# A change to a kernel

A Trainium2 kernel in Tile for eight cores. Each change is traced through the code before it is run; then its result is given, and at the end why.

## The inputs

From the reference program:

~~~python
D_MODEL = 1024
BATCH = 1
SEQ = 1024
DEPTH = 2
GRID_W = 64
CTX_LEN = 256
N_MIXERS = 2
D_RNN = 1024
RG_HEADS = 8
RG_BLOCK = D_RNN // RG_HEADS
RG_CONV = 4
RG_C = 8.0
POOL_WINDOWS = (2, 4, 8, 16)
N_POOL_GROUPS = len(POOL_WINDOWS)
POOL_GROUP = D_MODEL // N_POOL_GROUPS
D_FF = 3 * D_MODEL
FFN_CONV = 3
N_MOD = 6
N_RG_LAYERS = (DEPTH + 1) // 2
N_POOL_LAYERS = DEPTH // 2
EPS = 1e-6
kernel_name = "hybrid_rglru_pool_dit_trunk"
_drawn_inputs = setup_float32
def setup_float32(seed: int = 0) -> dict:
    key = jax.random.key(0)
    ks = iter(jax.random.split(key, 32))
    f32 = jnp.float32
    def nrm(shape, scale):
        return jax.random.normal(next(ks), shape, f32) * scale
    a0 = jax.random.uniform(next(ks), (N_RG_LAYERS, 2, D_RNN), f32, 0.9, 0.999)
    return {
        "x": nrm((BATCH, SEQ, D_MODEL), 1.0),
        "c": nrm((BATCH, D_MODEL), 1.0),
        "ctx": nrm((BATCH, CTX_LEN, D_MODEL), 1.0),
        "c_ctx": nrm((D_MODEL,), 1.0),
        "ada_w": nrm((DEPTH, D_MODEL, N_MOD * D_MODEL), 0.5 * D_MODEL ** -0.5),
        "ada_b": nrm((DEPTH, N_MOD * D_MODEL), 0.01),
        "norm_pre_mix": 1.0 + nrm((DEPTH, D_MODEL), 0.05),
        "norm_post_mix": 1.0 + nrm((DEPTH, D_MODEL), 0.05),
        "norm_pre_ffn": 1.0 + nrm((DEPTH, D_MODEL), 0.05),
        "norm_post_ffn": 1.0 + nrm((DEPTH, D_MODEL), 0.05),
        "rg_w_in": nrm((N_RG_LAYERS, D_MODEL, 2 * D_RNN), D_MODEL ** -0.5),
        "rg_conv_w": nrm((N_RG_LAYERS, RG_CONV, D_RNN), RG_CONV ** -0.5),
        "rg_conv_b": nrm((N_RG_LAYERS, D_RNN), 0.01),
        "rg_gate_a_w": nrm((N_RG_LAYERS, 2, RG_HEADS, RG_BLOCK, RG_BLOCK), RG_BLOCK ** -0.5),
        "rg_gate_a_b": nrm((N_RG_LAYERS, 2, D_RNN), 0.01),
        "rg_gate_x_w": nrm((N_RG_LAYERS, 2, RG_HEADS, RG_BLOCK, RG_BLOCK), RG_BLOCK ** -0.5),
        "rg_gate_x_b": nrm((N_RG_LAYERS, 2, D_RNN), 0.01),
        "rg_lambda": jnp.log(a0) - jnp.log1p(-a0),
        "rg_w_out": nrm((N_RG_LAYERS, D_RNN, D_MODEL), D_RNN ** -0.5),
        "pool_w": nrm((N_POOL_LAYERS, N_POOL_GROUPS, POOL_GROUP, POOL_GROUP), POOL_GROUP ** -0.5),
        "pool_b": nrm((N_POOL_LAYERS, D_MODEL), 0.01),
        "pool_scale": 1.0 + nrm((N_POOL_LAYERS, D_MODEL), 0.1),
        "ffn_w_up": nrm((DEPTH, D_MODEL, 2 * D_FF), D_MODEL ** -0.5),
        "ffn_conv_w": nrm((DEPTH, FFN_CONV, D_FF), FFN_CONV ** -0.5),
        "ffn_conv_b": nrm((DEPTH, D_FF), 0.01),
        "ffn_w_down": nrm((DEPTH, D_FF, D_MODEL), D_FF ** -0.5),
    }
def setup_float32(seed=0):
    import zlib
    import numpy as np
    out = dict(_drawn_inputs(seed))
    spreads = {}
    factors = {'ctx': 4.244,
     'norm_post_mix': 2.679,
     'norm_post_ffn': 2.917,
     'rg_conv_b': 6.093,
     'rg_gate_a_b': 39.289,
     'rg_gate_x_b': 23.543,
     'pool_b': 8.0,
     'ffn_conv_b': 8.0}
    for name, (base, spread) in spreads.items():
        noise = np.random.default_rng([zlib.crc32(name.encode()), seed]).standard_normal(out[name].shape)
        drawn = base * np.exp(spread * noise) if base else spread * noise
        out[name] = __import__('jax').numpy.asarray(drawn.astype(out[name].dtype))
    for name, factor in factors.items():
        out[name] = (out[name] * factor).astype(out[name].dtype)
    return out
def setup_inputs():
    return {k: jnp.asarray(v).astype(jnp.bfloat16) for k, v in setup_float32(0).items()}
~~~

## The kernel

This version passes the check below. Parts that the changes do not touch are left out, as marked.

~~~python
import numpy as np
import concourse.bass as bass
import concourse.tile as tile
from concourse import mybir
from concourse.libnrt import PhysicalAddress, get_dma_mask_from_physical, logical_to_physical_core_id
F32 = mybir.dt.float32
BF = mybir.dt.bfloat16
A = mybir.ActivationFunctionType
OP = mybir.AluOpType
ET = mybir.EngineType
GROUPS = [list(range(8))]
EPS = 1e-6
LNEXP = "natural_log_exp_and_others"
S8 = ("core_a", "core_b", "hbm")
CUT = ((0, 24), (24, 72), (72, 128))
PIECE = ((0, 80), (80, 128))
def input_shard_spec():
    return {
        "x": (None, S8, None),
        "ctx": (None, S8, None),
        "rg_conv_w": (None, None, S8),
        "rg_conv_b": (None, S8),
# ... lines 23 to 34 left out
        def band(n):
            t = np.arange(n)
            lo, hi = np.clip(t - w // 2, 0, n), np.clip(t + w // 2, 0, n)
            s = np.arange(n)[:, None]
            return ((s >= lo[None]) & (s < hi[None])).astype(np.float32), (hi - lo).astype(np.float32)
        br, cr = band(16)
        bc, cc = band(64)
# ... lines 42 to 47 left out
def kernel(tc, ins, outs):
# ... lines 49 to 51 left out
    ins = {k: t[tuple(slice(None) for _ in t.shape)] for k, t in ins.items()}
# ... lines 53 to 58 left out
    pid = nc.sync.partition_id()
    with tc.sbuf_pool(name="persist", bufs=1) as P:
        with tc.manual_schedule(engines={ET.PE, ET.Activation, ET.DVE, ET.Pool, ET.SP}):
            body(tc, nc, ins, out, tabs, pid, P)
def body(tc, nc, ins, out, tabs, pid, P):
    v, act, pe, gp, sp = nc.vector, nc.scalar, nc.tensor, nc.gpsimd, nc.sync
    def after(d, on):
        tc.add_manual_dep(
            d.ins, on.ins.name,
            mybir.DependencyInfo(mybir.DependencyClass.Sync, mybir.DependencyReason.DATA),
            reason="order")
        return d
    def pt(shape, dt, name, **kw):
        return P.tile(shape, dt, name=name, **kw)
    class Exchange:
        def __init__(self, outs_):
            self.outs = outs_
            self.cm = tc.collective(replica_groups=GROUPS, shared_outs=outs_, sems=len(outs_))
        def __enter__(self):
            self.cc = self.cm.__enter__()
            return self
        def __exit__(self, *a):
            return self.cm.__exit__(*a)
        def send(self, i, mine, **kw):
            n = self.cc.remote_dma_broadcast_einops(self.outs[i], mine, remote_sem=self.cc.sems[i], **kw)
            self.cc.wait_inc(self.cc.sems[i], n, acquire=[self.outs[i]])
    GATHER = dict(repeat="R p f -> S p R f")
    A2A = dict(rearrange="R p (S f) -> S p R f")
    ident = pt([128, 128], BF, "ident")
    ones_f = pt([128, 128], F32, "ones_f")
    ones_s = pt([128, 128], BF, "ones_s")
# ... lines 90 to 92 left out
    r0 = pt([16, 128], BF, "r0")
    ra_ = pt([112, 128], BF, "ra_")
    rs_ = pt([11, 128], BF, "rs_")
    rb_ = pt([72, 128], BF, "rb_")
    x_in = pt([128, 1024], BF, "x_in")
    ctx_in = pt([128, 1024], BF, "ctx_in", tag="x2")[0:32, :]
    ada0v = ins["ada_w"][0].rearrange("(k p) n -> p k n", p=128)
    ada1v = ins["ada_w"][1].rearrange("(k p) n -> p k n", p=128)
# ... lines 101 to 103 left out
    adaB = arenaA[:, 2048:6144].rearrange("p (k n) -> p k n", k=8)
    ada1 = pt([128, 8192], BF, "arenaB", tag="wd1")[:, 0:6144].rearrange("p (k n) -> p k n", k=8)
    arenaC = pt([128, 8192], BF, "arenaC", tag="wd2")
    def carve(o, shape):
        n = int(np.prod(shape[1:]))
        t = arenaC[:, o:o + n]
        return t.rearrange("p (k n) -> p k n", k=shape[1]) if len(shape) == 3 else t
    winr = carve(0, [128, 8, 128])
    wing = carve(1024, [128, 8, 128])
    wlr = carve(2048, [128, 8, 128])
    wlg = carve(3072, [128, 8, 128])
    wc = carve(4096, [128, 8, 128])
    gw = pt([128, 4, 128], BF, "gw")
    sp.dma_start(out=x_in[:], in_=ins["x"][0])
    sp.dma_start(out=r0[0:8, :], in_=ins["c"][0].rearrange("(a b) -> a b", b=128))
    sp.dma_start(out=r0[8:16, :], in_=ins["c_ctx"].rearrange("(a b) -> a b", b=128))
    sp.dma_start(out=ra_[0:16, :], in_=ins["norm_pre_mix"].rearrange("l (a b) -> (l a) b", b=128))
    sp.dma_start(out=ra_[16:112, :], in_=ins["ada_b"].rearrange("l (a b) -> (l a) b", b=128))
    sp.dma_start(out=ctx_in, in_=ins["ctx"][0])
    sp.dma_start(out=adaA, in_=ada0v[:, :, bass.ds(pid * 256, 256)])
    sp.dma_start(out=winr, in_=wiv[:, :, bass.ds(pid * 128 + 1024, 128)])
    for o, n, src in (
            (0, 4, ins["rg_conv_w"][0]),
            (4, 1, ins["rg_conv_b"]),
            (5, 2, ins["rg_gate_a_b"][0]),
            (7, 2, ins["rg_gate_x_b"][0]),
            (9, 2, ins["rg_lambda"][0])):
        sp.dma_start(out=rs_[o:o + n, :], in_=src)
    gp.memset(ident[:], 0.0)
    gp.affine_select(out=ident[:], in_=ident[:], compare_op=OP.not_equal, fill=1.0, base=0,
                     pattern=[[-1, 128]], channel_multiplier=1)
    v.memset(mhalf[:], -0.5)
    v.memset(epsc[:], EPS)
    v.memset(ones_f[:], 1.0)
    v.memset(ones_s[:], 1.0)
    wz = pt([128, 512], BF, "wz")
    v.memset(wz[:], 0.0)
    act.activation(junk[:], epsc[:], A.Tanh)
    parA = pt([128, 112], F32, "parA")
    parS = pt([128, 11], F32, "parS")
    parB = pt([128, 72], F32, "parB")
    sil = pt([128, 16], BF, "sil")
# ... lines 146 to 148 left out
    xhat = pt([128, 1024], BF, "xhat")
    xT = [pt([128, 8, b - a], BF, f"xT{c}") for c, (a, b) in enumerate(CUT)]
    xall = [pt([128, 8, 8, b - a], BF, f"xall{c}") for c, (a, b) in enumerate(CUT)]
    resT = pt([128, 8, 128], BF, "resT")
    x1T = pt([128, 8, 128], BF, "x1T")
    x1 = pt([128, 1024], BF, "x1")
    x2 = None
    wup = [pt([128, 8, 1024], BF, "wup0", tag="wup0")[:, :, 0:768], pt([128, 8, 768], BF, "wup1")]
    w_out = pt([128, 8, 1024], BF, "w_out", tag="big16")
    gya = pt([128, 8, 128], BF, "gya")
    mod0 = pt([128, 48, 2], F32, "mod0")
    mod1 = pt([128, 48], F32, "mod1")
    def small(name, n=1, p=128):
        return pt([p, n], F32, name)
    def by_core(t, c):
        return t.rearrange("p (r t) -> p r t", r=8)[:, :, CUT[c][0]:CUT[c][1]]
    def cols(ps, c):
        return ps[:, 0:8 * (CUT[c][1] - CUT[c][0])]
    def cols_r(ps, c):
        return cols(ps, c).rearrange("p (r i) -> p r i", r=8)
    def halves(t):
        return [t[:, 0:512], t[:, 512:1024]]
    def adab(l, o, n):
        return parA[:, 16 + 48 * l + o:16 + 48 * l + o + n]
    def mcols(l, j):
        return mod0[:, 8 * j:8 * j + 8, 0] if l == 0 else mod1[:, 8 * j:8 * j + 8]
    def pool_rstd(parts, n, name):
        m = small(name + "_m", p=n)
        v.tensor_scalar(m[:], parts[0], parts[1], EPS, OP.add, OP.add)
        r = small(name + "_r", p=n)
        gp.tensor_tensor(r[:], m[:], mhalf[0:n, :], OP.pow)
        return r
    def prefetch(func):
        act.activation(junk[:], epsc[:], func)
    def warm(n, ps, on=None):
        for i in range(n):
            m = pe.matmul(ps[:, 0:512], lhsT=ones_s[:], rhs=wz[:], start=True, stop=True)
            if i == 0 and on is not None:
                after(m, on)
    def make_row(name, gate, gain, eng):
        gc = small(name + "_c", 8)
        eng.tensor_tensor(gc[:], gate, gain, OP.mult)
# ... lines 191 to 195 left out
        def spread(h, ps_of):
            ps[h] = ps_of(f"{name}_p{h}")
            pe.matmul(ps[h][:], lhsT=ones_f[:], rhs=d[:, 4 * h:4 * h + 4, :], start=True, stop=True)
        def finish(h):
            act.copy(row[:, 512 * h:512 * h + 512], ps[h][:])
        return row, spread, finish
    def load_up(l, gate):
        wv = ins["ffn_w_up"][l].rearrange("(k p) n -> p k n", p=128)
        for j in range(2):
            for q in range(2):
                d = sp.dma_start(out=wup[l][:, 4 * q:4 * q + 4, 384 * j:384 * j + 384],
                                 in_=wv[:, 4 * q:4 * q + 4, bass.ds(pid * 384 + 3072 * j, 384)])
                after(d, gate)
    def down_pieces(l):
        wv = ins["ffn_w_down"][l].rearrange("(r m p) n -> m p r n", r=8, m=3)
        ts = [pt([128, 8, 1024], BF, f"wd{l}{m}", tag=f"wd{m}") for m in range(3)]
        todo = [(m, q) for m in range(3) for q in range(4)]
        def load(n, gate):
            for _ in range(min(n, len(todo))):
                m, q = todo.pop(0)
                after(sp.dma_start(out=ts[m][:, 2 * q:2 * q + 2, :], in_=wv[m][:, 2 * q:2 * q + 2, :]), gate)
        return ts, load
    def shift_col(l):
        sh = pt([128, 8], BF, f"shf{l}")
        gp.tensor_copy(sh[:], mcols(l, 3))
        return sh
    def up_bias(l, sh, ps):
        for m in range(6):
            for k in range(8):
                pe.matmul(ps[:, m:m + 1], lhsT=wup[l][:, k, 128 * m:128 * m + 128], rhs=sh[:, k:k + 1],
                          start=(k == 0), stop=(k == 7))
        b = small(f"upb{l}", 6)
        return b, lambda eng: (eng.copy if eng is act else eng.tensor_copy)(b[:], ps[:, 0:6])
    def up_fold(l, on_act):
        af = small(f"af{l}", 8)
        v.scalar_tensor_tensor(af[:], mcols(l, 4), 1.0, parB[:, 16 + 8 * l:24 + 8 * l], OP.add, OP.mult)
        for k in range(8):
            w = wup[l][:, k, :]
            if k in on_act:
                act.activation(w, w, A.Copy, scale=af[:, k:k + 1])
            else:
                v.tensor_scalar(w, w, af[:, k:k + 1], None, OP.mult)
    with tc.sbuf_pool(name="rg", bufs=1) as B, tc.psum_pool(name="smps", bufs=2) as SM:
        def bt(shape, dt, name, **kw):
            return B.tile(shape, dt, name=name, **kw)
        def sm(shape, dt, name):
            return SM.tile(shape, dt, name=name, tag="sm")
        flat = lambda t: t[:].rearrange("p r k i -> p r (k i)")
        gA = bt([128, 8, 4], F32, "gA")
        call = bt([128, 8, 8, 32], BF, "call")
        ex = Exchange([gA[:]] + [flat(xall[c]) for c in range(3)] + [flat(call)])
        ex.__enter__()
        p0 = sm([128, 16], BF, "p0")
        pe.transpose(p0[:], r0[:], ident[0:16, 0:16])
        th0 = bt([128, 16], F32, "th0")
        s0 = [small(f"x0s{h}") for h in range(2)]
        act.activation(sq[:], x_in[:, 0:512], A.Square, scale=1.0 / 32.0, accum_out=s0[0][:])
        sqd = bt([128, 512], BF, "sqd")
        v.scalar_tensor_tensor(sqd[:], x_in[:, 512:1024], 1.0 / 1024.0, x_in[:, 512:1024], OP.mult, OP.mult,
                               accum_out=s0[1][:])
        act.activation(th0[:], p0[:], A.Tanh, scale=0.5)
        rx = pool_rstd([s0[0][:], s0[1][:]], 128, "x0")
        th1 = bt([128, 16], F32, "th1")
        v.tensor_scalar(th1[:], th0[:], 0.5, 0.5, OP.mult, OP.add)
        v.tensor_tensor(sil[:], th1[:], p0[:], OP.mult)
        zpool = tc.psum_pool(name="zps", bufs=1)
        Z = zpool.__enter__()
        def zt(name, n=512):
            return Z.tile([128, 512], F32, name=name)[:, 0:n]
        v.tensor_scalar(xhat[:, 0:512], x_in[:, 0:512], rx[:], None, OP.mult)
        act.activation(xhat[:, 512:1024], x_in[:, 512:1024], A.Copy, scale=rx[:])
        xp = sm([128, 8, 128], BF, "xp")
        for fb in range(8):
            pe.transpose(xp[:, fb, :], xhat[:, 128 * fb:128 * fb + 128], ident[:])
        v.tensor_copy(xT[2][:], xp[:, :, slice(*CUT[2])])
        mps = sm([128, 2, 2], F32, "mpsA")
        for i in range(2):
            for k in range(8):
                pe.matmul(mps[:, i, :], lhsT=adaA[:, k, 128 * i:128 * i + 128], rhs=silv[:, k, :],
                          start=(k == 0), stop=(k == 7))
        mA = bt([128, 4], F32, "mA")
        v.tensor_copy(mA[:], mps[:].rearrange("p i s -> p (i s)"))
        act.copy(xT[1][:], xp[:, :, slice(*CUT[1])])
        v.tensor_copy(xT[0][:], xp[:, :, slice(*CUT[0])])
        ex.send(0, mA[:], **GATHER)
        for c in (2, 1, 0):
            ex.send(1 + c, xT[c][:].rearrange("p k i -> p (k i)"), **GATHER)
        sc0 = [small(f"c0s{h}", p=32) for h in range(2)]
        for h in range(2):
            act.activation((sq, sqb)[h][0:32, :], ctx_in[:, 512 * h:512 * h + 512], A.Square, scale=1.0 / 32.0,
                           accum_out=sc0[h][:])
        rcx = pool_rstd([sc0[0][:], sc0[1][:]], 32, "c0")
        p1 = sm([128, 112], BF, "p1")
        wps = zt("wps")
        pe.transpose(p1[:], ra_[:], ident[0:112, 0:112])
        v.tensor_copy(parA[:], p1[:])
        warm(6, wps)
        spl = bt([128, 2], F32, "spl")
        rl = bt([128, 1027], BF, "rl")
        rc = bt([128, 259], BF, "rc")
        v.tensor_tensor(mod0[:, 0:16, :], gA[:].rearrange("p r (i s) -> p (r i) s", s=2),
                        adab(0, 0, 16).unsqueeze(2).to_broadcast([128, 16, 2]), OP.add)
        acol = bt([128, 2, 8], F32, "acol")
        shb = bt([128, 2, 8], BF, "shb")
        v.scalar_tensor_tensor(acol[:, 0], mod0[:, 8:16, 0], 1.0, parA[:, 0:8], OP.add, OP.mult)
        for k in range(8):
            v.tensor_scalar(wlr[:, k, :], winr[:, k, :], acol[:, 0, k:k + 1], None, OP.mult)
        for s in range(2):
            v.tensor_copy(shb[:, s], mod0[:, 0:8, s])
        chat = bt([32, 1024], BF, "chat")
        v.tensor_scalar(chat[:], ctx_in[:], rcx[:], None, OP.mult)
        v.scalar_tensor_tensor(acol[:, 1], mod0[:, 8:16, 1], 1.0, parA[:, 0:8], OP.add, OP.mult)
        cps = sm([128, 8, 32], BF, "cps")
        cT = bt([128, 8, 32], BF, "cT")
        recA = zt("recA")
        rec = [recA, zt("rec1"), zt("rec2"), recA[:, 256:512]]
        rlv = rl[:, 2:1026]
        pb = sm([128, 4], F32, "pb")
        zb = bt([128, 4], F32, "zb")
        def z_mm(c):
            for k in range(8):
                z = pe.matmul(cols(rec[c], c), lhsT=wlr[:, k, :], rhs=xall[c][:, :, k, :],
                              start=(k == 0), stop=(k == 7))
            return z
        def z_out(c):
            act.activation(by_core(rlv, c), cols_r(rec[c], c), A.Identity, bias=zb[:, 0:1])
        z_mm(2)
        for s in range(2):
            for k in range(8):
                pe.matmul(pb[:, s:s + 1], lhsT=winr[:, k, :], rhs=shb[:, s, k:k + 1], start=(k == 0), stop=(k == 7))
        for fb in range(8):
            pe.transpose(cps[:, fb, :], chat[:, 128 * fb:128 * fb + 128], ident[0:32, 0:32])
        p2 = sm([128, 11], BF, "p2")
        pe.transpose(p2[:], rs_[:], ident[0:11, 0:11])
        v.tensor_copy(zb[:, 0:2], pb[:, 0:2])
        v.tensor_copy(cT[:], cps[:])
        v.tensor_copy(parS[:], p2[:])
        ex.send(4, cT[:].rearrange("p k i -> p (k i)"), **GATHER)
        ex.__exit__(None, None, None)
        for k in range(8):
            v.tensor_scalar(wc[:, k, :], winr[:, k, :], acol[:, 1, k:k + 1], None, OP.mult)
        cl = bt([128, 2], F32, "cl")
        cln = bt([128, 2], F32, "cln")
        hb = bt([128, 4], F32, "hb")
        v.tensor_scalar(hb[:], parS[:, 5:9], 0.5, None, OP.mult)
        dg = bt([128, 4, 128], BF, "dg")
        for k in range(4):
            v.tensor_scalar(dg[:, k, :], ident[:], parS[:, k:k + 1], None, OP.mult)
        for t, n in ((rl, 1027), (rc, 259)):
            v.memset(t[:, 0:2], 0.0)
            v.memset(t[:, n - 1:n], 0.0)
        z_out(2)
        act.activation(spl[:], parS[:, 9:11], A.Softplus, scale=-1.0)
        prefetch(A.Tanh)
        v.tensor_scalar(cl[:], spl[:], 4.0, None, OP.mult)
        v.tensor_scalar(cln[:], spl[:], -4.0, None, OP.mult)
        z = z_mm(1)
        for d in range(2):
            for j, key in enumerate(("rg_gate_a_w", "rg_gate_x_w")):
                after(sp.dma_start(out=gw[:, 2 * d + j, :], in_=ins[key][0, d, 0]), z)
        z_out(1)
        z_mm(0)
        z_out(0)
        for k in range(8):
            z = pe.matmul(rec[3], lhsT=wc[:, k, :], rhs=call[:, :, k, :], start=(k == 0), stop=(k == 7))
        v.tensor_scalar(rc[:, 2:258], rec[3], zb[:, 1:2], None, OP.add)
        after(sp.dma_start(out=adaB, in_=ada0v[:, :, bass.ds(pid * 512 + 2048, 512)]), z)
        after(sp.dma_start(out=wing, in_=wiv[:, :, bass.ds(pid * 128, 128)]), z)
        for o, n, src in (
                (0, 16, ins["norm_post_mix"].rearrange("l (a b) -> (l a) b", b=128)),
# ... lines 366 to 368 left out
                (66, 6, ins["ffn_conv_b"].rearrange("l (m b) -> (l m) b", b=128))):
            after(sp.dma_start(out=rb_[o:o + n, :], in_=src), z)
        load_up(0, z)
        cv = [zt("cv0"), zt("cv1"), rec[1][:, 0:256]]
        ub = bt([128, 1536], BF, "ub")
        cb = parS[:, 4:5]
        for n in range(2):
            for k in range(4):
# ... lines 377 to 386 left out
        PS = gpool.__enter__()
        def gate_mm(d, which):
            ps = PS.tile([128, 1536], F32, name=f"gt{d}{which}", tag="big")
            base = 0 if d == 0 else 256
            cuts = (0, 512, 1024, 1280)
            for a, b in zip(cuts, cuts[1:]):
                pe.matmul(ps[:, a:b], lhsT=gw[:, 2 * d + which, :], rhs=ub[:, base + a:base + b],
                          start=True, stop=True)
            return ps
        def gate_act(ps, d, which):
            th = bt([128, 1280], BF if which else F32, f"th{d}{which}", tag=f"thi{d}" if which else "thr")
            act.activation(th[:], ps[:, 0:1280], A.Tanh, scale=0.5, bias=hb[:, 2 * which + d:2 * which + d + 1])
            return th
        def exp_a(d, thr):
            a = bt([128, 1280], F32, f"a{d}")
            act.activation(a[:], thr[:], A.Exp, scale=cln[:, d:d + 1], bias=cln[:, d:d + 1])
            return a
        def tanh_t(d, thr):
            t = bt([128, 1280], BF, f"t{d}")
            act.activation(t[:], thr[:], A.Tanh, scale=cl[:, d:d + 1], bias=cl[:, d:d + 1])
            return t
        def w_of(d, thi):
            w = bt([128, 1280], BF, f"w{d}")
            v.scalar_tensor_tensor(w[:], thi[:], 1.0, ub[:, 256 * d:256 * d + 1280], OP.add, OP.mult)
            return w
        def q_of(d, a, eng):
            q = bt([128, 1280], BF, f"q{d}", tag="q")
            eng.tensor_tensor(q[:], a[:], a[:], OP.mult)
            return q
        def v_of(d, q, t):
            v.scalar_tensor_tensor(t[:], q[:], 1.0, t[:], OP.add, OP.mult)
            return t
# ... lines 419 to 421 left out
        a0 = exp_a(0, thr0)
        q0 = q_of(0, a0, gp)
        thi0 = gate_act(g01, 0, 1)
        w0 = w_of(0, thi0)
        for k in range(8):
            v.tensor_scalar(wlg[:, k, :], wing[:, k, :], acol[:, 0, k:k + 1], None, OP.mult)
        g10 = gate_mm(1, 0)
        g11 = gate_mm(1, 1)
# ... lines 430 to 440 left out
        mB = bt([128, 4], F32, "mB")
        mpsB = sm([128, 4], F32, "mpsB")
        for i in range(4):
            for k in range(8):
                zB = pe.matmul(mpsB[:, i:i + 1], lhsT=adaB[:, k, 128 * i:128 * i + 128], rhs=sil[:, k:k + 1],
                               start=(k == 0), stop=(k == 7))
        gB = bt([128, 8, 4], F32, "gB")
        gM1 = bt([128, 8, 6], F32, "gM1")
        ex = Exchange([gB[:], gM1[:], gya[:]])
        ex.__enter__()
        act.copy(mB[:], mpsB[:])
        ex.send(0, mB[:], **GATHER)
        wov = ins["rg_w_out"][0].rearrange("(k p) n -> p k n", p=128)
        for q in range(2):
            after(sp.dma_start(out=ada1[:, 4 * q:4 * q + 4], in_=ada1v[:, 4 * q:4 * q + 4, bass.ds(pid * 768, 768)]), zB)
        for q in range(4):
            after(sp.dma_start(out=w_out[:, 2 * q:2 * q + 2, :], in_=wov[:, 2 * q:2 * q + 2, :]), zB)
        gpt = PS.tile([128, 1536], F32, name="gps", tag="big")
        gps = [gpt[:, 512 * c:512 * c + 512] for c in range(3)]
        for c in range(3):
            for k in range(8):
                pe.matmul(cols(gps[c], c), lhsT=wlg[:, k, :], rhs=xall[c][:, :, k, :], start=(k == 0), stop=(k == 7))
        xrp = sm([128, 8, 128], BF, "xrp")
        for fb in range(8):
            pe.transpose(xrp[:, fb, :], x_in[:, 128 * fb:128 * fb + 128], ident[:])
        pB = sm([128, 72], BF, "pB")
        pe.transpose(pB[:], rb_[:], ident[0:72, 0:72])
        mm1 = bt([128, 6], F32, "mm1")
        mps1 = PS.tile([128, 512], F32, name="mps1", tag="big")
        for i in range(6):
            for k in range(8):
                pe.matmul(mps1[:, i:i + 1], lhsT=ada1[:, k, 128 * i:128 * i + 128], rhs=sil[:, k:k + 1],
                          start=(k == 0), stop=(k == 7))
        half = 640
        def mul_w(d, lo, hi, b, w, eng=v):
            eng.tensor_tensor(b[:, lo:hi], b[:, lo:hi], w[:, lo:hi], OP.mult)
        def scan_part(d, lo, hi, b, h, a, first):
            if d == 0:
                init = 0.0 if first else h[:, lo - 1:lo]
                return v.tensor_tensor_scan(h[:, lo:hi], a[:, lo:hi], b[:, lo:hi], init, OP.mult, OP.add)
            init = 0.0 if first else h[:, hi:hi + 1]
            s = slice(hi - 1, lo - 1 if lo else None, -1)
            return v.tensor_tensor_scan(h[:, s], a[:, s], b[:, s], init, OP.mult, OP.add)
        m0, m1 = (bt([128, 1280], BF, f"m{d}") for d in range(2))
        h0, h1 = (bt([128, 1280], BF, f"h{d}") for d in range(2))
        act.activation(m0[:, 0:half], v0[:, 0:half], A.Sqrt, scale=0.25)
        act.activation(m1[:, half:1280], v1[:, half:1280], A.Sqrt, scale=0.25)
        act.activation(m0[:, half:1280], v0[:, half:1280], A.Sqrt, scale=0.25)
        act.activation(m1[:, 0:half], v1[:, 0:half], A.Sqrt, scale=0.25)
        v.tensor_copy(zb[:, 2:3], pb[:, 2:3])
        act.copy(parB[:], pB[:])
        act.copy(mm1[:], mps1[:, 0:6])
        mul_w(0, 0, half, m0, w0)
        scan_part(0, 0, half, m0, h0, a0, True)
        mul_w(1, half, 1280, m1, w1, gp)
        mul_w(0, half, 1280, m0, w0)
        scan_part(0, half, 1280, m0, h0, a0, False)
        mul_w(1, 0, half, m1, w1, gp)
        ex.send(1, mm1[:], **GATHER)
        gg = bt([128, 1024], BF, "gg")
        for c in range(3):
            act.activation(by_core(gg[:], c), cols_r(gps[c], c), A.Gelu_apprx_tanh, bias=zb[:, 2:3])
        act.copy(resT[:], xrp[:])
        gp.tensor_tensor(mod0[:, 16:48, 0], gB[:].rearrange("p r i -> p (r i)"), adab(0, 16, 32), OP.add)
        ubias0, upb0 = up_bias(0, shift_col(0), sm([128, 512], F32, "ub0"))
        upb0(act)
        Gf, Gf_spread, Gf_done = make_row("Gf0", mcols(0, 5), parB[:, 32:40], gp)
        for h in range(2):
            Gf_spread(h, lambda n: sm([128, 512], F32, n))
        wps = PS.tile([128, 1536], F32, name="wps2", tag="big")
        warm(2, wps)
        scan_part(1, half, 1280, m1, h1, a1, True)
        ysum = bt([128, 1024], BF, "ysum")
        gy = bt([128, 1024], BF, "gy")
        def out_part(lo, hi):
            v.tensor_tensor(ysum[:, lo:hi], h0[:, 256 + lo:256 + hi], h1[:, lo:hi], OP.add)
            v.tensor_tensor(gy[:, lo:hi], ysum[:, lo:hi], gg[:, lo:hi], OP.mult)
# ... lines 518 to 531 left out
    with tc.sbuf_pool(name="ffn", bufs=1, reuse_waits="tile") as C, \
            tc.psum_pool(name="fps", bufs=1, reuse_waits="tile") as PS:
        def ct(shape, dt, name, **kw):
            return C.tile(shape, dt, name=name, **kw)
        def ps_up(name, shape=(128, 512), dt=F32):
            return PS.tile(list(shape), dt, name=name, tag="up", bufs=6)
        def ps_y(name, shape=(128, 512)):
            return [PS.tile(list(shape), F32, name=f"{name}{h}", tag="y", bufs=2) for h in range(2)]
        def stage_feat(name, mm, gcol, xres, xnew, loads, fill):
            ns = [b - a for a, b in CUT]
            y = [PS.tile([128, 8, ns[h]], F32, name=f"{name}y{h}", tag="y", bufs=2) if h < 2
# ... lines 543 to 549 left out
            def tmp(key, h):
                t[h][key] = ct([128, 8, ns[h]], BF, f"{name}{key}{h}", tag=f"st{key}{h}")
                return t[h][key]
            def mms(h, fbs):
                for fb in fbs:
                    mm(y[h], fb, *CUT[h])
            def mean(h, i, key):
                if msp[h][i] is None:
                    msp[h][i] = ps_up(f"{name}ms{h}{i}", (128, ns[h]))
                for fb in range(8):
                    pe.matmul(msp[h][i][:], lhsT=ones_s[:], rhs=t[h][key][:, fb, :], start=(fb == 0), stop=(fb == 7))
            def rs(h, i):
                l = ct([128, 64], F32, f"{name}l{h}{i}", tag=f"stl{h}{i}")[:, 0:ns[h]]
                act.activation(l, msp[h][i][:], A.Ln, bias=epsc[:])
                r = ct([128, 64], BF, f"{name}r{h}{i}", tag=f"str{h}{i}")[:, 0:ns[h]]
                act.activation(r, l, A.Exp, scale=-0.5)
                return r.unsqueeze(1).to_broadcast([128, 8, ns[h]])
            def square(key, h, src):
                return act.activation(tmp(key, h)[:], src, A.Square, scale=1.0 / 32.0)
            def gain(h):
                return v.tensor_tensor(tmp("yg", h)[:], y[h][:], gcol[:].unsqueeze(2).to_broadcast([128, 8, ns[h]]),
                                       OP.mult)
            def combine(h, r):
                tt = tmp("t", h)
                v.tensor_tensor(tt[:], t[h]["yg"][:], r, OP.mult)
                v.tensor_tensor(xnew[:, :, hs[h]], tt[:], xres[:, :, hs[h]], OP.add)
            def send(h, r):
                v.tensor_tensor(xT[h][:], xnew[:, :, hs[h]], r, OP.mult)
                ex.send(h, xT[h][:].rearrange("p k i -> p (k i)"), **GATHER)
# ... lines 579 to 602 left out
            def step0():
                mean(2, 0, "sa")
                combine(2, rs(2, 0))
            def step1():
                square("sb", 2, xnew[:, :, hs[2]])
            def step2():
                mean(2, 1, "sb")
                send(2, rs(2, 1))
                ex.__exit__(None, None, None)
            return [step0, step1, None, step2]
        def to_tokens(src, dst, name):
            ps = ps_up(name, (128, 1024), BF)
            for fb in range(8):
                pe.transpose(ps[:, 128 * fb:128 * fb + 128], src[:, fb, :], ident[:])
            act.copy(dst[:], ps[:])
        def ffn(l, wd, load_wd, ubias, name, steps):
# ... lines 619 to 624 left out
            def up(j, c, nload):
                ps = ps_up(f"{name}up{j}{c}")
                for k in range(8):
                    i = pe.matmul(cols(ps, c), lhsT=wf[:, k, 128 * j:128 * j + 128], rhs=xall[c][:, :, k, :],
                                  start=(k == 0), stop=(k == 7))
                load_wd(nload, i)
                return ps
            def evac(ps, j, c):
                dst = ub[j][:, 1:1025] if j < 3 else vb[j - 3][:]
                act.activation(by_core(dst, c), cols_r(ps, c), A.Identity, bias=ubias[:, j:j + 1])
            def cw(k, m):
                o = 48 + 9 * l + 3 * k + m
                return parB[:, o:o + 1]
# ... lines 638 to 651 left out
            def gelu(m, c1):
                g = ct([128, 1024], BF, f"{name}g{m}", tag="g", bufs=2)
                act.activation(g[:], c1[:], A.Gelu_apprx_tanh)
                gl[m] = g
            def glu(m, ex):
                a = ct([128, 1024], BF, f"{name}a{m}", tag="a", bufs=2)
                v.tensor_tensor(a[:], gl[m][:], vb[m][:], OP.mult)
                ex.send(m, a[:], **A2A)
# ... lines 660 to 686 left out
        def down_tok(rv, wd, name):
            y = ps_y(name + "y")
            for m in range(3):
                for h in range(2):
                    for r in range(8):
                        i = pe.matmul(y[h][:], lhsT=rv[m][:, r, :], rhs=wd[m][:, r, 512 * h:512 * h + 512],
                                      start=(m == 0 and r == 0), stop=(m == 2 and r == 7))
                        if m == 0 and h == 0 and r == 0:
                            first = i
            return y, first
        gate1 = []
        def mm_out(y, fb, lo, hi):
            for r in range(8):
                gate1.append(pe.matmul(y[:, fb, :], lhsT=w_out[:, r, 128 * fb:128 * fb + 128],
                                       rhs=gya[:, r, lo:hi], start=(r == 0), stop=(r == 7)))
        wd0, load_wd0 = down_pieces(0)
        steps = stage_feat("T1", mm_out, gm, resT, x1T, lambda: load_wd0(2, gate1[0]), lambda: None)
        def step4():
            to_tokens(x1T, x1, "x1p")
# ... lines 706 to 711 left out
        Q = pt([128, 8, 1024], BF, "Q", tag="big16")
# ... lines 713 to 717 left out
        after(sp.dma_start(out=onehot[:], in_=tabs["oh"][bass.ds(pid, 1)].to_broadcast([128, 8])), first)
        ic = pt([128, 1024], F32, "ic", tag="rowdiag")
        after(sp.dma_start(out=ic[:], in_=tabs["ic"][bass.ds(grp, 1)].to_broadcast([128, 1024])), first)
        amod = small("amod", 8)
        v.scalar_tensor_tensor(amod[:], mcols(1, 1), 1.0, parA[:, 8:16], OP.add, OP.mult)
        wps = ps_up("wps4")
# ... lines 724 to 735 left out
        def rstd(name, src, bias):
            r = small(name)
            act.activation(r[:], src, A.Ln, bias=bias)
            act.activation(r[:], r[:], A.Exp, scale=-0.5)
            return r
# ... lines 741 to 744 left out
        v.tensor_tensor(halves(x2)[0], t0[:], halves(x1)[0], OP.add)
        act.activation(sqb[:], halves(x2)[1], A.Square, scale=1.0 / 32.0, accum_out=sx[1][:])
        v.scalar_tensor_tensor(sq[:], halves(x2)[0], 1.0 / 1024.0, halves(x2)[0], OP.mult, OP.mult,
                               accum_out=sx[0][:])
# ... lines 749 to 751 left out
        v.tensor_scalar(xhat[:, 0:768], x2[:, 0:768], r2[:], None, OP.mult)
        act.activation(xhat[:, 768:1024], x2[:, 768:1024], A.Copy, scale=r2[:])
        xr = ct([128, 8, 128], BF, "xr")
        pr = ct([128, 8, 128], BF, "pr")
        pT = ct([128, 1024], BF, "pT")
        with Exchange([xr[:], pr[:]]) as ex:
            ex.send(0, xhat[:], **A2A)
            x2p = ps_up("x2p", (128, 8, 128), BF)
            for fb in range(8):
                pe.transpose(x2p[:, fb, :], x2[:, 128 * fb:128 * fb + 128], ident[:])
            act.copy(resT[:], x2p[:])
            warm(6, wps)
            upb1(v)
            ohm = ct([128, 8], F32, "ohm")
# ... lines 766 to 769 left out
            v.tensor_tensor(gm1[:], mcols(1, 2), parB[:, 8:16], OP.mult)
            wd1, load_wd1 = down_pieces(1)
            pw = ct([128, 8, 256], BF, "pw")
            psc = ct([128, 1024], BF, "psc")
            pbr = ct([1, 1024], BF, "pbr")
            up_fold(1, (6, 7))
            for n, (lo, hi) in enumerate(((0, 512), (512, 896), (896, 1024))):
                ps = ps_up(f"pq{n}")[:, 0:hi - lo]
                for s in range(8):
                    i = pe.matmul(ps, lhsT=xr[:, s, :], rhs=Q[:, s, lo:hi], start=(s == 0), stop=(s == 7))
                    if n == 0 and s == 0:
                        after(sp.dma_start(out=pw[:], in_=ins["pool_w"][0].rearrange("g (k p) n -> p (g k) n", p=128)), i)
                        after(sp.dma_start(out=psc[:], in_=ins["pool_scale"].to_broadcast([128, 1024])), i)
                        after(sp.dma_start(out=pbr[:], in_=ins["pool_b"]), i)
                v.scalar_tensor_tensor(pT[:, lo:hi], ps, asel[:], ic[:, lo:hi], OP.mult, OP.mult)
            ex.send(1, pT[:], **A2A)
            wps = ps_up("wps5")
            warm(7, wps)
            pws = ct([128, 8, 256], BF, "pws")
            v.tensor_tensor(pws[:].rearrange("p (g k) n -> p g k n", k=2), pw[:].rearrange("p (g k) n -> p g k n", k=2),
                            psc[:].rearrange("p (g n) -> p g n", g=4).unsqueeze(2).to_broadcast([128, 4, 2, 256]), OP.mult)
            v.tensor_tensor(pbs[0:1, :], pbr[:], psc[0:1, :], OP.mult)
        gate3 = []
        def mm_pool(y, fb, lo, hi):
            pe.matmul(y[:, fb, :], lhsT=pbs[:, 128 * fb:128 * fb + 128], rhs=ones_s[:, lo:hi], start=True, stop=False)
            for k in range(2):
                b = 2 * (fb // 2) + k
                gate3.append(pe.matmul(y[:, fb, :], lhsT=pws[:, b, 128 * (fb % 2):128 * (fb % 2) + 128],
                                       rhs=pr[:, b, lo:hi], start=False, stop=(k == 1)))
        steps = stage_feat("T3", mm_pool, gm1, resT, x1T, lambda: load_wd1(2, gate3[0]),
                           lambda: warm(5, ps_up("wps6")))
        ev = [pt([128, 8, 1024], BF, "ev0", tag="big16"), pt([128, 8, 1024], BF, "ev1", tag="wup0")]
        xres = (x1, x2)
        def step4():
            for h, (lo, hi) in enumerate(PIECE):
                gp.memset(ev[h][0:hi - lo], 0.0)
                ps = ps_up(f"x3p{h}", (128, 1024), BF)
                for fb in range(8):
                    pe.transpose(ps[0:hi - lo, 128 * fb:128 * fb + 128], x1T[:, fb, lo:hi], ident[:])
                act.copy(xres[h][0:hi - lo, :], ps[0:hi - lo, :])
        steps.append(step4)
        rv = ffn(1, wd1, load_wd1, ub1, "f1", steps)
        gm3 = small("gm3", 8)
        v.tensor_tensor(gm3[:], mcols(1, 5), parB[:, 40:48], OP.mult)
        np_ = [hi - lo for lo, hi in PIECE]
        y = [[t[:, 0:4 * np_[0]].rearrange("p (k i) -> p k i", k=4) for t in ps_y("y4")],
             [ps_up(f"y4b{g}")[:, 0:4 * np_[1]].rearrange("p (k i) -> p k i", k=4) for g in range(2)]]
        ms = [ps_up(f"ms4{h}", (128, 1)) for h in range(2)]
        xop = [[ps_up(f"xo0{g}", (128, 512), BF) for g in range(2)], None]
        def clear(h):
            for g in range(2):
                pe.matmul(y[h][g].rearrange("p k i -> p (k i)"), lhsT=wz[:, 0:128], rhs=wz[:, 0:4 * np_[h]],
                          start=True, stop=False)
        def down(h, m, fbs):
            for fb in fbs:
                for r in range(8):
                    pe.matmul(y[h][fb // 4][:, fb % 4, :], lhsT=wd1[m][:, r, 128 * fb:128 * fb + 128],
                              rhs=rv[m][:, r, slice(*PIECE[h])], start=False,
                              stop=(m == 2 and fb % 4 == 3 and r == 7))
        def head(h):
            n = 8 * np_[h]
            fold = lambda t: t[:, 0:n].rearrange("p (k i) -> p k i", k=8)
            sa = fold(ct([128, 1024], BF, f"T4sa{h}", tag="c1", bufs=2))
            yg_ = fold(ct([128, 1024], BF, f"T4yg{h}", tag="g", bufs=2))
            def gain(g):
                return v.tensor_tensor(yg_[:, 4 * g:4 * g + 4], y[h][g],
                                       gm3[:, 4 * g:4 * g + 4].unsqueeze(2).to_broadcast([128, 4, np_[h]]), OP.mult)
            def square(g):
                return act.activation(sa[:, 4 * g:4 * g + 4], y[h][g], A.Square, scale=1.0 / 32.0)
            s0 = square(0)
            g1 = gain(1)
            after(square(1), g1)
            after(gain(0), s0)
            return sa, yg_
        def finish(h, sa, yg_):
            n = np_[h]
            if xop[h] is None:
                xop[h] = [PS.tile([128, 512], BF, name=f"xo{h}{g}", tag="y", bufs=2) for g in range(2)]
            for fb in range(8):
                pe.matmul(ms[h][0:n, :], lhsT=sa[:, fb, :], rhs=ones_s[:, 0:1], start=(fb == 0), stop=(fb == 7))
            for g in (1, 0):
                for k in range(4):
                    pe.transpose(xop[h][g][0:n, 128 * k:128 * k + 128], yg_[:, 4 * g + k, :], ident[:])
            r = small(f"T4r{h}")[0:n, :]
            act.activation(r, ms[h][0:n, :], A.Ln, bias=epsc[0:n, :])
            act.activation(r, r, A.Exp, scale=-0.5)
            xo = ct([128, 1024], BF, f"T4x{h}", tag=f"vb{h}")[0:n, :]
            xr_ = halves(xres[h][0:n, :])
            t1 = ct([128, 512], BF, f"T4t{h}", tag="T2t")[0:n, :]
            act.activation(t1, xop[h][1][0:n, :], A.Copy, scale=r)
            v.scalar_tensor_tensor(halves(xo)[0], xop[h][0][0:n, :], r, xr_[0], OP.mult, OP.add)
            v.tensor_tensor(halves(xo)[1], t1, xr_[1], OP.add)
            return xo
        clear(0)
        clear(1)
# ... lines 865 to 867 left out
        down(1, 0, range(6))
        xo = [finish(0, *part)]
        down(1, 0, range(6, 8))
        down(1, 1, range(8))
        down(1, 2, range(8))
        xo.append(finish(1, *head(1)))
        dst = [ev[h][0:np_[h]] for h in range(2)]
        with tc.collective(replica_groups=GROUPS, shared_outs=dst, sems=2) as cc:
            for arm in tc.SwitchCoreId([ET.Pool], n=256):
                rank = arm.logical % 8
                phys = [logical_to_physical_core_id(arm.logical - rank + q, arm.node_id_4, trn_type="TRN2")
                        for q in range(8)]
                mask = [get_dma_mask_from_physical(p, phys[0]) for p in phys]
                to = PhysicalAddress.from_phys(phys[0])
                for h in range(2):
                    cc.remote_dma(dst[h][:, rank], xo[h], remote_sem=cc.sems[h], pid=to.pnc,
                                  routing_id=to.rid, dma_engine_mask=mask[rank])
                    if rank == 0:
                        cc.wait_inc(cc.sems[h], sum(bin(m).count("1") for m in mask), acquire=[dst[h]])
            ov = out[0].rearrange("(r t) n -> t r n", r=8)
            for h in range(2):
                sp.dma_start(out=ov[slice(*PIECE[h])], in_=dst[h])
~~~

## The check

Each version is built for the chip and then run in the instruction-level simulator with its race detector on. The run must end, and the outputs must be finite and agree with the reference within bounds. A version can fail by a data race, a semaphore race, a deadlock, NaN or inf, wrong values, a read of memory that it has not written, or a refusal by the build. The simulator fills memory that was never written with NaN and refuses most reads of bytes that still belong to an earlier tile. Tile gives a tile its slot at its first write; tiles of one tag take their slots in the order in which the code first writes them, while other ready work may be reordered; a deadlock over slots is found when the kernel is built.

## Change 1, to the kernel above

~~~diff
--- before.py
+++ after.py
@@ -114,11 +114,11 @@
     wlg = carve(3072, [128, 8, 128])
     wc = carve(4096, [128, 8, 128])
     gw = pt([128, 4, 128], BF, "gw")
+    gp.dma_start(out=ra_[16:112, :], in_=ins["ada_b"].rearrange("l (a b) -> (l a) b", b=128))
+    gp.dma_start(out=ra_[0:16, :], in_=ins["norm_pre_mix"].rearrange("l (a b) -> (l a) b", b=128))
     sp.dma_start(out=x_in[:], in_=ins["x"][0])
     sp.dma_start(out=r0[0:8, :], in_=ins["c"][0].rearrange("(a b) -> a b", b=128))
     sp.dma_start(out=r0[8:16, :], in_=ins["c_ctx"].rearrange("(a b) -> a b", b=128))
-    sp.dma_start(out=ra_[0:16, :], in_=ins["norm_pre_mix"].rearrange("l (a b) -> (l a) b", b=128))
-    sp.dma_start(out=ra_[16:112, :], in_=ins["ada_b"].rearrange("l (a b) -> (l a) b", b=128))
     sp.dma_start(out=ctx_in, in_=ins["ctx"][0])
     sp.dma_start(out=adaA, in_=ada0v[:, :, bass.ds(pid * 256, 256)])
     sp.dma_start(out=winr, in_=wiv[:, :, bass.ds(pid * 128 + 1024, 128)])
@@ -285,11 +285,14 @@
             act.activation((sq, sqb)[h][0:32, :], ctx_in[:, 512 * h:512 * h + 512], A.Square, scale=1.0 / 32.0,
                            accum_out=sc0[h][:])
         rcx = pool_rstd([sc0[0][:], sc0[1][:]], 32, "c0")
-        p1 = sm([128, 112], BF, "p1")
+        p1 = sm([128, 123], BF, "p1")
         wps = zt("wps")
-        pe.transpose(p1[:], ra_[:], ident[0:112, 0:112])
-        v.tensor_copy(parA[:], p1[:])
-        warm(6, wps)
+        pe.transpose(p1[:, 0:112], ra_[:], ident[0:112, 0:112])
+        v.tensor_copy(parA[:], p1[:, 0:112])
+        warm(4, wps)
+        pe.transpose(p1[:, 112:123], rs_[:], ident[0:11, 0:11])
+        chat = bt([32, 1024], BF, "chat")
+        act.activation(chat[:], ctx_in[:], A.Copy, scale=rcx[:])
         spl = bt([128, 2], F32, "spl")
         rl = bt([128, 1027], BF, "rl")
         rc = bt([128, 259], BF, "rc")
@@ -302,11 +305,16 @@
             v.tensor_scalar(wlr[:, k, :], winr[:, k, :], acol[:, 0, k:k + 1], None, OP.mult)
         for s in range(2):
             v.tensor_copy(shb[:, s], mod0[:, 0:8, s])
-        chat = bt([32, 1024], BF, "chat")
-        v.tensor_scalar(chat[:], ctx_in[:], rcx[:], None, OP.mult)
+        v.tensor_copy(parS[:], p1[:, 112:123])
+        act.activation(spl[:], parS[:, 9:11], A.Softplus, scale=-1.0)
+        prefetch(A.Tanh)
         v.scalar_tensor_tensor(acol[:, 1], mod0[:, 8:16, 1], 1.0, parA[:, 0:8], OP.add, OP.mult)
         cps = sm([128, 8, 32], BF, "cps")
         cT = bt([128, 8, 32], BF, "cT")
+        for fb in range(8):
+            pe.transpose(cps[:, fb, :], chat[:, 128 * fb:128 * fb + 128], ident[0:32, 0:32])
+        v.tensor_copy(cT[:], cps[:])
+        ex.send(4, cT[:].rearrange("p k i -> p (k i)"), **GATHER)
         recA = zt("recA")
         rec = [recA, zt("rec1"), zt("rec2"), recA[:, 256:512]]
         rlv = rl[:, 2:1026]
@@ -323,14 +331,7 @@
         for s in range(2):
             for k in range(8):
                 pe.matmul(pb[:, s:s + 1], lhsT=winr[:, k, :], rhs=shb[:, s, k:k + 1], start=(k == 0), stop=(k == 7))
-        for fb in range(8):
-            pe.transpose(cps[:, fb, :], chat[:, 128 * fb:128 * fb + 128], ident[0:32, 0:32])
-        p2 = sm([128, 11], BF, "p2")
-        pe.transpose(p2[:], rs_[:], ident[0:11, 0:11])
         v.tensor_copy(zb[:, 0:2], pb[:, 0:2])
-        v.tensor_copy(cT[:], cps[:])
-        v.tensor_copy(parS[:], p2[:])
-        ex.send(4, cT[:].rearrange("p k i -> p (k i)"), **GATHER)
         ex.__exit__(None, None, None)
         for k in range(8):
             v.tensor_scalar(wc[:, k, :], winr[:, k, :], acol[:, 1, k:k + 1], None, OP.mult)
@@ -345,8 +346,6 @@
             v.memset(t[:, 0:2], 0.0)
             v.memset(t[:, n - 1:n], 0.0)
         z_out(2)
-        act.activation(spl[:], parS[:, 9:11], A.Softplus, scale=-1.0)
-        prefetch(A.Tanh)
         v.tensor_scalar(cl[:], spl[:], 4.0, None, OP.mult)
         v.tensor_scalar(cln[:], spl[:], -4.0, None, OP.mult)
         z = z_mm(1)
@@ -453,13 +452,13 @@
         wov = ins["rg_w_out"][0].rearrange("(k p) n -> p k n", p=128)
         for q in range(2):
             after(sp.dma_start(out=ada1[:, 4 * q:4 * q + 4], in_=ada1v[:, 4 * q:4 * q + 4, bass.ds(pid * 768, 768)]), zB)
-        for q in range(4):
-            after(sp.dma_start(out=w_out[:, 2 * q:2 * q + 2, :], in_=wov[:, 2 * q:2 * q + 2, :]), zB)
         gpt = PS.tile([128, 1536], F32, name="gps", tag="big")
         gps = [gpt[:, 512 * c:512 * c + 512] for c in range(3)]
         for c in range(3):
             for k in range(8):
-                pe.matmul(cols(gps[c], c), lhsT=wlg[:, k, :], rhs=xall[c][:, :, k, :], start=(k == 0), stop=(k == 7))
+                zg = pe.matmul(cols(gps[c], c), lhsT=wlg[:, k, :], rhs=xall[c][:, :, k, :], start=(k == 0), stop=(k == 7))
+        for q in range(4):
+            after(sp.dma_start(out=w_out[:, 2 * q:2 * q + 2, :], in_=wov[:, 2 * q:2 * q + 2, :]), zg)
         xrp = sm([128, 8, 128], BF, "xrp")
         for fb in range(8):
             pe.transpose(xrp[:, fb, :], x_in[:, 128 * fb:128 * fb + 128], ident[:])
@@ -798,7 +797,7 @@
                                        rhs=pr[:, b, lo:hi], start=False, stop=(k == 1)))
         steps = stage_feat("T3", mm_pool, gm1, resT, x1T, lambda: load_wd1(2, gate3[0]),
                            lambda: warm(5, ps_up("wps6")))
-        ev = [pt([128, 8, 1024], BF, "ev0", tag="big16"), pt([128, 8, 1024], BF, "ev1", tag="wup0")]
+        ev = [pt([128, 8, 1024], BF, "ev0", tag="big16")[:, 0:7], pt([128, 8, 1024], BF, "ev1", tag="wup0")[:, 0:7]]
         xres = (x1, x2)
         def step4():
             for h, (lo, hi) in enumerate(PIECE):
@@ -812,34 +811,34 @@
         gm3 = small("gm3", 8)
         v.tensor_tensor(gm3[:], mcols(1, 5), parB[:, 40:48], OP.mult)
         np_ = [hi - lo for lo, hi in PIECE]
-        y = [[t[:, 0:4 * np_[0]].rearrange("p (k i) -> p k i", k=4) for t in ps_y("y4")],
-             [ps_up(f"y4b{g}")[:, 0:4 * np_[1]].rearrange("p (k i) -> p k i", k=4) for g in range(2)]]
+        FBS = (slice(0, 6), slice(6, 8))
+        y = [[t[:, 0:w * np_[h]].rearrange("p (k i) -> p k i", k=w) for t, w in zip(ts, (6, 2))]
+             for h, ts in enumerate((ps_y("y4"), [ps_up(f"y4b{g}") for g in range(2)]))]
         ms = [ps_up(f"ms4{h}", (128, 1)) for h in range(2)]
         xop = [[ps_up(f"xo0{g}", (128, 512), BF) for g in range(2)], None]
         def clear(h):
             for g in range(2):
-                pe.matmul(y[h][g].rearrange("p k i -> p (k i)"), lhsT=wz[:, 0:128], rhs=wz[:, 0:4 * np_[h]],
-                          start=True, stop=False)
+                pe.matmul(y[h][g].rearrange("p k i -> p (k i)"), lhsT=wz[:, 0:128],
+                          rhs=wz[:, 0:(6, 2)[g] * np_[h]], start=True, stop=False)
         def down(h, m, fbs):
             for fb in fbs:
                 for r in range(8):
-                    pe.matmul(y[h][fb // 4][:, fb % 4, :], lhsT=wd1[m][:, r, 128 * fb:128 * fb + 128],
+                    pe.matmul(y[h][fb // 6][:, fb % 6, :], lhsT=wd1[m][:, r, 128 * fb:128 * fb + 128],
                               rhs=rv[m][:, r, slice(*PIECE[h])], start=False,
-                              stop=(m == 2 and fb % 4 == 3 and r == 7))
+                              stop=(m == 2 and fb in (5, 7) and r == 7))
         def head(h):
             n = 8 * np_[h]
             fold = lambda t: t[:, 0:n].rearrange("p (k i) -> p k i", k=8)
             sa = fold(ct([128, 1024], BF, f"T4sa{h}", tag="c1", bufs=2))
             yg_ = fold(ct([128, 1024], BF, f"T4yg{h}", tag="g", bufs=2))
             def gain(g):
-                return v.tensor_tensor(yg_[:, 4 * g:4 * g + 4], y[h][g],
-                                       gm3[:, 4 * g:4 * g + 4].unsqueeze(2).to_broadcast([128, 4, np_[h]]), OP.mult)
+                return v.tensor_tensor(yg_[:, FBS[g]], y[h][g],
+                                       gm3[:, FBS[g]].unsqueeze(2).to_broadcast([128, (6, 2)[g], np_[h]]), OP.mult)
             def square(g):
-                return act.activation(sa[:, 4 * g:4 * g + 4], y[h][g], A.Square, scale=1.0 / 32.0)
-            s0 = square(0)
-            g1 = gain(1)
-            after(square(1), g1)
-            after(gain(0), s0)
+                return act.activation(sa[:, FBS[g]], y[h][g], A.Square, scale=1.0 / 32.0)
+            for g in range(2):
+                square(g)
+                gain(g)
             return sa, yg_
         def finish(h, sa, yg_):
             n = np_[h]
@@ -847,7 +846,7 @@
                 xop[h] = [PS.tile([128, 512], BF, name=f"xo{h}{g}", tag="y", bufs=2) for g in range(2)]
             for fb in range(8):
                 pe.matmul(ms[h][0:n, :], lhsT=sa[:, fb, :], rhs=ones_s[:, 0:1], start=(fb == 0), stop=(fb == 7))
-            for g in (1, 0):
+            for g in (0, 1):
                 for k in range(4):
                     pe.transpose(xop[h][g][0:n, 128 * k:128 * k + 128], yg_[:, 4 * g + k, :], ident[:])
             r = small(f"T4r{h}")[0:n, :]
@@ -880,10 +879,15 @@
                 mask = [get_dma_mask_from_physical(p, phys[0]) for p in phys]
                 to = PhysicalAddress.from_phys(phys[0])
                 for h in range(2):
-                    cc.remote_dma(dst[h][:, rank], xo[h], remote_sem=cc.sems[h], pid=to.pnc,
-                                  routing_id=to.rid, dma_engine_mask=mask[rank])
-                    if rank == 0:
-                        cc.wait_inc(cc.sems[h], sum(bin(m).count("1") for m in mask), acquire=[dst[h]])
+                    if rank:
+                        cc.remote_dma(dst[h][:, rank - 1], xo[h], remote_sem=cc.sems[h], pid=to.pnc,
+                                      routing_id=to.rid, dma_engine_mask=mask[rank])
+                    else:
+                        if h == 0:
+                            cc.wait_entry_barrier(synchronizes=dst)
+                        cc.wait_inc(cc.sems[h], sum(bin(m).count("1") for m in mask[1:]), acquire=[dst[h]])
             ov = out[0].rearrange("(r t) n -> t r n", r=8)
             for h in range(2):
-                sp.dma_start(out=ov[slice(*PIECE[h])], in_=dst[h])
+                sp.dma_start(out=ov[slice(*PIECE[h]), 0], in_=xo[h])
+            for h in range(2):
+                sp.dma_start(out=ov[slice(*PIECE[h]), 1:8], in_=dst[h])
~~~

### Trace

1. Hunks in order.
 - The two `ra_` loads move from `sp` to `gp`, ahead of the ident memset.
 - `p1` grows to [128,123] and takes the `rs_` transpose; warm goes from 6 to 4; `chat` moves from DVE to ACT.
 - `parS`, `spl` and the Tanh prefetch move up; the `cps` transposes, the `cT` copy and `ex.send(4, ...)` move ahead of `z_mm(2)`; `p2` disappears (tag "sm", bufs 2).
 - The `w_out` loads are gated on `zg` instead of `zB`.
 - `ev` is cut to 7 slots.
 - The last `y` split goes from 4+4 to 6+2; two `after` edges in `head` go; the transpose order in `finish` is swapped.
 - In the last collective rank 0 stops sending; ranks 1..7 write slot `rank - 1`; rank 0 gets `wait_entry_barrier`; the output is written in two parts.

2. `ra_` loads. Rows 16..111 and 0..15 are disjoint and together make 112, the rows that `pe.transpose(p1[:, 0:112], ra_[:], ...)` reads. Source and tile are both BF, so no cast occurs, and a plain load is legal from the Pool queue. Two queues carry no order between them, but the reader depends on each write through Tile. Closed.

3. `p1` contents. The second transpose writes columns 112..122, starting at byte 224, a multiple of 4. Its 11 elements are odd in number. The Trainium skill says that a 2-byte transpose writes in 4-byte words and pairs a lone last slot with zero, so the half-word of column 123 is zeroed. That is past the tile's 246 bytes but inside its padded bank, and no one reads it. Columns 0..111 are not hit.

4. Does the second transpose collide with `v.tensor_copy(parA[:], p1[:, 0:112])`? PE writes and DVE reads one bank at disjoint columns. Tile orders same-bank accesses of two engines within one tensor, so the transpose waits for the copy. The copy needs only the first transpose. The later `parS` copy depends on the second. No accumulation lives in that bank, so cleared bits do no harm.

5. Slots of tag "sm", by first write: p0 in 0, xp in 1, mpsA in 0 once p0 is read, p1 in 0 once `mA` is copied out of mpsA. Then `cps` takes 1 once xp's three copies are done. `pb` takes 0, only after `v.tensor_copy(parS[:], p1[:, 112:123])`. `pb` stays until `v.tensor_copy(zb[:, 2:3], pb[:, 2:3])`, and slot 1 comes free at the `cT` copy for mpsB and later tiles. Previously `pb` likewise held one slot while `p2` and the rest used the other.

6. Is there a cycle? PE order: p1 first part, warm, p1 second part, `cps`, `z_mm(2)`, `pb`. `cps` needs `chat` on ACT, which needs `rcx`, whose `pool_rstd` is issued earlier. The `pb` matmuls need the `parS` copy. DVE order: parA, mod0 (needs `gA`), acol, wlr, shb, parS, acol context, `cT`, then zb. `parS` needs only PE work issued before `cps`; `cT` needs `cps`, which does not need `pb`. ACT's Softplus stands behind `chat`, so its wait for `parS` cannot hold `cps` up. Acyclic.

7. Moved names. `chat` is now allocated before its ACT write; `rcx` is [32,1], matching 32 partitions. `spl` is allocated on the line after `chat`, before Softplus. `cl` and `cln` still read it later. `hb`, `dg` and `cb` read `parS` after its copy. `ex.send(4, ...)` still precedes `ex.__exit__`, and `call` is read only after that. `z_out(2)` is Identity with bias `zb`, copied earlier.

8. `w_out` gate. `zg` is the last of 24 matmuls, c=2, k=7. Those read `wlg` and `xall`, neither loaded by a later SP transfer; the `ada1` loads stay before. No wait leads from `zg` back to `w_out`, whose reader is `mm_out`.

9. Final split shapes. h=0: 6*80=480 and 2*80=160 fp32 columns; h=1: 288 and 96. Each fits 512. `clear` writes exactly those widths. `fb // 6`, `fb % 6`: fb 0 gives (0,0), 5 gives (0,5), 6 gives (1,0), 7 gives (1,1). Stops fall at 5 and 7, the last of each tile. Lines 865 to 867, which call `down` and `head` for h=0, are left out; the function signatures there did not change.

10. Dropped `after` edges: can ACT and DVE now read one bank together? The old edges ordered square(1) behind gain(1) and gain(0) behind square(0). Now square(g) is issued before gain(g) on the same tile, and Tile's same-bank tracking makes the DVE read wait. The front of the kernel relies on that too: `v.tensor_copy(xT[2])` and `act.copy(xT[1])` read `xp` with no manual edge. Gain(0) may overlap square(1), but these lie in different tiles and so different banks.

11. `finish`. Transposes cover fb 0..3 then 4..7 from `yg_`, which FBS fills over 0:6 and 6:8, all eight. `xop[1]` takes the two "y" slots once `head(0)` has read y4. The "up" tag still holds y4b twice, ms twice and xo0 twice, six.

12. Last collective. Rank 1 writes slot 0, rank 4 slot 3, rank 7 slot 6, all inside `ev[...][:, 0:7]`. The wait counts `mask[1:]`, exactly the seven senders, each using `mask[rank]`. Semaphore h receives only piece h. Could a sender land before rank 0's memset? `dst` is declared as shared_outs, and rank 0, now without a send, waits explicitly with `wait_entry_barrier(synchronizes=dst)` before its first `wait_inc`. Its internals are not printed.

13. Output. `ov[..., 0]` is [80,1024] or [48,1024], matching `xo[h]`; `ov[..., 1:8]` matches the 7-slot `dst`. Slot j holds rank j+1, so the blocks land properly. `acquire=[dst[h]]` orders rank 0's read. On other ranks `dst` holds the memset zeros, so no unwritten read. They now also write their own `xo` into block 0; how outputs are collected is not printed, but only rank 0 ever held the full result.

14. Weighing. No fault followed. The riskiest new access is the remote write into rank 0's seven slots, closed by the entry barrier and the `mask[1:]` count; next is the shared `p1` bank, closed by bank-level ordering. The forecast is a pass, with residual doubt over the barrier call and the unprinted output handling.

Verdict before the run: it passes the check (chance of passing: 82 in 100).

### Result

The version passed the check.

## Why change 1 passed

A near version deadlocked:

~~~text
concourse.bass_interp.DeadlockException: Deadlock detected!
Core 0, ins I-2225, InstTensorTensor from kernel.py::835 deadlocked waiting for instruction I-2226, InstActivation from kernel.py::838 to complete in instruction I-2225
Core 0, ins I-2226, InstActivation from kernel.py::838 deadlocked waiting for instruction I-2225, InstTensorTensor from kernel.py::835 to complete in instruction I-2226
Core 0, ins I-2227, InstTensorTensor from kernel.py::835 deadlocked waiting for instruction I-2228, InstActivation from kernel.py::838 to complete in instruction I-2227
[cut]
~~~

From that version to this one:

~~~diff
--- before.py
+++ after.py
@@ -838,5 +838,6 @@
                 return act.activation(sa[:, FBS[g]], y[h][g], A.Square, scale=1.0 / 32.0)
             for g in range(2):
-                after(gain(g), square(g))
+                square(g)
+                gain(g)
             return sa, yg_
         def finish(h, sa, yg_):
@@ -883,4 +884,6 @@
                                       routing_id=to.rid, dma_engine_mask=mask[rank])
                     else:
+                        if h == 0:
+                            cc.wait_entry_barrier(synchronizes=dst)
                         cc.wait_inc(cc.sems[h], sum(bin(m).count("1") for m in mask[1:]), acquire=[dst[h]])
             ov = out[0].rearrange("(r t) n -> t r n", r=8)
~~~

The place easiest to break is `head`, where ScalarE's `square(g)` and VectorE's `gain(g)` both read the bank of `y[h][g]`. The Trainium skill says that the two must not read one bank and quadrant together, reads against reads included. Tile's bank tracking closes this: of a same-bank pair on two engines within one tile, the later in program order waits for the earlier. The passing lines call `square(g)` first and then `gain(g)`, so that edge points one way and no manual edge is needed.

The near version wrote `after(gain(g), square(g))`. Python evaluates the arguments left to right, so `gain(g)` is issued first and the tracker makes `square(g)` wait for it: the two share only the bank of `y[h][g]`, and the message shows that wait. `after` then makes its first argument wait for its second, so `gain(g)` waits for `square(g)`.

The message names the cycle: InstTensorTensor I-2225 waits for InstActivation I-2226, which waits for I-2225. I-2227 waits for I-2228 likewise; the line for I-2228 itself is cut off.

The two waits come from the message; the direction of the manual edge comes from the code. The second hunk, the entry barrier, is not named in the printed part of the message, so this pair of runs does not show whether it was needed. The kernel before the change also had manual edges here, but `s0 = square(0)` came before `after(gain(0), s0)` and `g1` before `after(square(1), g1)`, so each agreed with issue order.

The trace in hindsight. The forecast was right. Step 10 decided it: `square(g)` is issued before `gain(g)`, so same-bank tracking makes the VectorE read wait with no manual edge. The pass agrees, and the near run shows what an edge against issue order does. Recounted: widths 480, 160, 288 and 96 fit 512 fp32 columns, and tag "up" holds two tiles each of `y4b`, `ms4` and `xo0`, six in all. Step 9 describes calls in left-out lines, and step 13 rests partly on unprinted output handling; the pass settles both for the simulator. Nothing here was run on a chip.

To carry over. When manual order edges between two engines' reads of one PSUM bank are changed, check which instruction is issued first, with call arguments evaluated left to right: an edge that makes the earlier wait for the later closes a cycle with Tile's own same-bank edge.
